# A change to a kernel

A Trainium2 kernel in raw Bass. Each change is traced through the code before it is run; then its result is given, and at the end why.

## The inputs

From the reference program:

~~~python
D_MODEL = 1024
BATCH = 1
SEQ = 512
DEPTH = 2
CHUNK = 64
N_A_LAYERS = DEPTH // 2
N_B_LAYERS = DEPTH - N_A_LAYERS
A_WIDTH = 2 * D_MODEL
A_GROUP_LEN = 128
A_HEAD_CH = 128
A_HEADS = A_WIDTH // A_HEAD_CH
B_HEAD_DIM = 64
B_HEADS = D_MODEL // B_HEAD_DIM
B_WIDTH = B_HEADS * B_HEAD_DIM
B_PREV_CHUNKS = 8
B_BAND = (B_PREV_CHUNKS + 1) * CHUNK
B_LEFT_PAD = B_PREV_CHUNKS * CHUNK
REL_CLIP = 256
N_REL = 2 * REL_CLIP + 1
EPS = 1e-6
NEG_INF = -1e30
DEPTH_2 = 1
HG_HEADS = 8
HG_DIM = 128
HG_WIDTH = HG_HEADS * HG_DIM
HG_CHUNK = 32
MLA_HEADS = 8
QK_NOPE = 128
QK_ROPE = 64
QK_DIM = QK_NOPE + QK_ROPE
V_DIM = 128
Q_LORA = 3 * D_MODEL // 8
KV_LORA = D_MODEL // 4
MLA_WIDTH = MLA_HEADS * V_DIM
Q_BLOCK = 128
ROPE_THETA = 10000.0
N_BRANCH = 2
IN_SPLITS = (HG_WIDTH, HG_WIDTH, HG_WIDTH, HG_WIDTH,
             Q_LORA, KV_LORA, QK_ROPE, MLA_WIDTH,
             N_BRANCH * D_MODEL)
IN_COLS = sum(IN_SPLITS)
_drawn_inputs = setup_inputs
def setup_inputs(seed=0):
    out = dict(first_inputs(seed))
    for name, value in second_inputs(seed + 1).items():
        if name != "x":
            out[name + "_2"] = value
    return out
def setup_inputs(seed=0):
    import zlib
    import numpy as np
    out = dict(_drawn_inputs(seed))
    spreads = {}
    factors = {'a_norm_g': 3.305,
     'a_ln_g': 8.0,
     'a_ln_b': 8.0,
     'kv_norm_g': 8.0,
     'b_norm_g': 8.0,
     'final_norm_g': 2.71,
     'norm_g_2': 5.962,
     'b_gate_2': 8.0,
     'lb_logits_2': 8.0,
     'hg_norm_g_2': 28.646,
     'q_a_g_2': 8.0,
     'kv_a_g_2': 8.0,
     'final_norm_g_2': 7.745}
    for name, (base, spread) in spreads.items():
        noise = np.random.default_rng([zlib.crc32(name.encode()), seed]).standard_normal(out[name].shape)
        drawn = base * np.exp(spread * noise) if base else spread * noise
        out[name] = __import__('jax').numpy.asarray(drawn.astype(out[name].dtype))
    for name, factor in factors.items():
        out[name] = (out[name] * factor).astype(out[name].dtype)
    return out
~~~

## The kernel

This version passes the check below. Parts that the changes do not touch are left out, as marked.

~~~python
from contextlib import ExitStack
import numpy as np
import concourse.bass as bass
from concourse import mybir
F32 = mybir.dt.float32
F32R = mybir.dt.float32r
U32 = mybir.dt.uint32
ALU = mybir.AluOpType
ACT = mybir.ActivationFunctionType
P = 128
S = 512
D = 1024
KT = D // P
TT = S // P
AW = 2048
AH = AW // P
BH, BD = 16, 64
PAIRS = BH // 2
RELX = 640
HH = 8
# ... lines 21 to 28 left out
NOPE, ROPE = 128, 64
EPS = 1e-6
NEG = -1e30
SLAB = 1024
LOOKAHEAD = 3
WIDE = {"uq": QL * 2 * P, "ukv": KL * 2 * P}
# ... lines 35 to 43 stand in the diff
    return order + [("w3", n) for n in range(KT)]
ORDER = slab_order()
NSLAB = len(ORDER)
AT = {slab: n for n, slab in enumerate(ORDER)}
def slab_width(n):
    return WIDE.get(ORDER[n][0], SLAB)
VEC, _at = {}, 0
# ... lines 51 to 53 left out
    VEC[_name] = _at
    _at += _cols
NVEC = _at
# ... lines 57 to 61 left out
class Steps:
    def __init__(self, sem, names, rounds=1, prime=0):
        self.sem, self.names, self.rounds, self.prime = sem, list(names), rounds, prime
        self.n, self.next = len(self.names), 0
        assert len(set(self.names)) == self.n
    def did(self, name):
        assert self.names[self.next % self.n] == name, (name, self.names[self.next % self.n])
        self.next += 1
        return self.sem
    def at(self, name, r=0):
        return (r + self.prime) * self.n + (self.names.index(name) + 1)
    def all(self):
        return (self.rounds + self.prime) * self.n
def build(nc, xt, w, vecs, ws, bs, relx, consts, masks_hg, masks_ml, xs, rel_tab, out):
    ctx = ExitStack()
    with ctx:
        def sb(name, shape, dt, where=ctx):
            return where.enter_context(nc.sbuf_tensor(name, shape, dt))
        def sem(name):
            return ctx.enter_context(nc.semaphore(name))
        vec = sb("vec", [P, NVEC], F32)
        cst = sb("cst", [P, 2 * P + 1], F32)
        ident, ones, eps = cst[:, 0:P], cst[:, P:2 * P], cst[:, 2 * P:2 * P + 1]
# ... lines 85 to 90 left out
        hhi = sb("hhi", [P, KT, S], F32R)
        hlo = sb("hlo", [P, KT, S], F32R)
# ... lines 93 to 95 left out
        yhi = sb("yhi", [P, AH, S], F32R)
        with ExitStack() as scope:
            sq0 = sb("sq0", [P, 2, S], F32, scope)
            acc0 = sb("acc0", [P, S], F32, scope)
            r0 = sb("r0", [P, 2, S], F32, scope)
# ... lines 101 to 106 stand in the diff
            nacc = sb("nacc", [P, S], F32, scope)
            nr = sb("nr", [P, 2, S], F32, scope)
# ... lines 109 to 114 stand in the diff
            stats = sb("stats", [P, TT, 4, 6], F32, scope)
            mv = sb("mv", [P, TT, 2], F32, scope)
# ... lines 117 to 141 left out
        with ExitStack() as scope:
            he = sb("he", [P, S], F32, scope)
            hf = sb("hf", [P, S], F32, scope)
# ... lines 145 to 149 left out
            hq = sb("hq", [P, S], F32, scope)
# ... lines 151 to 162 left out
            hst = sb("hst", [P, TT - 1, P], F32, scope)
            hsts = [sb(n, [P, TT - 1, P], F32R, scope) for n in ("hsthi", "hstlo")]
# ... lines 165 to 171 stand in the diff
            mkp = sb("mkp", [ROPE, 2, S], F32R, scope)
            mm = sb("mm", [P, 2, S], F32, scope)
            mt1 = sb("mt1", [P, 2, S], F32, scope)
            with ExitStack() as part:
                dsq = sb("dsq", [P, QL + KL, S], F32, part)
# ... lines 177 to 192 left out
        banks = ctx.enter_context(nc.psum_tensor("banks", [P, 8 * S], F32))
        bank = [banks[:, i * S:(i + 1) * S] for i in range(8)]
# ... lines 195 to 201 left out
        st_x, st_rel, st_out = sem("st_x"), sem("st_rel"), sem("st_out")
        all_steps = []
        def steps(name, names, rounds=1, prime=0):
            s = Steps(sem(name), names, rounds, prime)
            all_steps.append(s)
            return s
        def numbered(name, n):
            return [f"{name}{i}" for i in range(n)]
# ... lines 210 to 215 left out
        def norm_steps(name, n, cut, squares=False):
            v = ["mean", "inv"]
            for t in range(n + 1):
                v += [f"full{t}"] if t < n else []
                if t >= 1:
                    v += [f"lo{t - 1}"] if cut else [f"acc{t - 1}"] if squares else []
            a = ["root"] + (numbered("hi", n) if cut else numbered("sq", n) if squares else [])
            return steps(name + "_pe", ["ms"]), steps(name + "_act", a), steps(name + "_dve", v)
        n0 = (None, steps("n0_act", ["root"] + numbered("hi", KT)),
# ... lines 225 to 232 stand in the diff
        vaA = steps("va_act", ["root"])
        vaV = steps("va_dve", ["mask", "aggr", "eps", "inv", "shift"])
        uzP = steps("uz_pe", ["mix0", "mix1", "turn0", "turn1"], 8, prime=1)
        uzA = steps("uz_act", ["vhi", "whi", "u0", "u1", "mixed0", "mixed1", "z0", "z1"], 8, prime=1)
        uzV = steps("uz_dve", ["norm", "vlo", "wlo"] + [f"{n}{q}" for q in range(2)
# ... lines 238 to 244 left out
                               "p1"], 8, prime=1)
        auP = steps("au_pe", ["t1", "o0", "o1"], 8)
# ... lines 247 to 254 stand in the diff
        hpA = steps("hp_act", ["q", "f", "log", "eb", "en", "ed", "fac", "khi", "kohi", "qhi", "qbhi"], HH)
        hpV = steps("hp_dve", ["k", "b", "rest", "t12", "t03", "pairs", "mid", "three0", "three1", "four", "qin", "kin",
                               "kout", "two", "three", "kb", "qb", "klo", "kolo", "qlo", "qblo"], HH)
        htP = steps("ht_pe", ["kt", "diag", "cross", "u", "o"], HH)
        htA = steps("ht_act", ["z", "kthi", "shi", "sthi"], HH)
# ... lines 260 to 284 left out
        def col(name, i=0):
            return vec[:, bass.ds(VEC[name] + i, 1)]
        def f32(ap):
            return ap.bitcast(F32)
        block = ctx.enter_context(nc.Block())
        @block.sync
        def _(sp):
# ... lines 292 to 303 left out
        def _(pool):
            for n in range(NSLAB):
                width = slab_width(n)
                pool.wait_ge(hi_done, n + 1)
                nc.gpsimd.tensor_tensor(wlo[:, n % 4, 0:width], raw[:, n % 2, 0:width], f32(whi[:, n % 4, 0:width]),
                                        ALU.subtract).then_inc(lo_done, 1)
        @block.tensor
        def _(pe):
            prime(pe, [uzP])
            def mm3(dst, a, b, first, last):
# ... lines 314 to 323 stand in the diff
                    if k == KT - 1:
                        done.then_inc(slab_used, 1)
                    if between:
                        between(k)
            def norm(steps_, ready, value):
                pe.wait_ge(ready, value)
                nc.tensor.matmul(bank[7][:, :], ones, nacc[:, :], start=True,
                                 stop=True).then_inc(steps_[0].did("ms"), 1)
            h = (hhi, hlo)
            y_lower = (yhi[:, 0:KT, :], ylo[:, 0:KT, :])
            y_upper = (yhi[:, KT:AH, :], ylo[:, KT:AH, :])
# ... lines 335 to 340 left out
            def mean_squares():
                pe.wait_ge(proV.sem, proV.at(f"acc{KT - 1}"))
                pe.wait_ge(proV.sem, proV.at("bb"))
                for t in range(TT):
                    tok = nc.tensor.matmul(bank[4][:, t:t + 1], acc0[:, t * P:(t + 1) * P], ones[:, 0:1], start=True,
# ... lines 346 to 348 left out
            for r in range(4):
                for j in range(4):
# ... lines 351 to 357 left out
                        pe.wait_ge(proV.sem, proV.at("mean"))
                        pe.wait_ge(n0[2].sem, n0[2].at("mean"))
                    for k in (2 * j, 2 * j + 1):
                        if r == 0:
                            pe.wait_ge(proV.sem, proV.at(f"lo{k}"))
                        for t in range(TT):
# ... lines 364 to 367 left out
                            done = mm3(bank[4 * (r % 2) + t], a, b, k == 0, k == KT - 1)
                    done.then_inc(slab_used, 1)
            pe.wait_ge(n0[2].sem, n0[2].all())
            for i in range(0, 8):
# ... lines 372 to 380 left out
                for q in range(2):
                    pe.wait_ge(uzA.sem, uzA.at(f"mixed{q}", i - 1))
                    cols = slice(q * P, (q + 1) * P)
# ... lines 384 to 455 left out
            pe.wait_ge(auV.sem, auV.all())
            for m in range(KT):
# ... lines 458 to 478 stand in the diff
                    pe.wait_ge(htV.sem, htV.at("st3", s - 1))
                for t in range(TT - 1):
                    last = nc.tensor.transpose(bank[4][:, t * P:(t + 1) * P], hkb[:, t, :], ident)
                last.then_inc(htP.did("kt"), 1)
            def hg_diagonal(s, t):
                if t == 0:
                    pe.wait_ge(hpV.sem, hpV.at("qlo", s))
                    if s >= 1:
                        pe.wait_ge(htV.sem, htV.at("diag", s - 1))
                cols = slice(t * P, (t + 1) * P)
# ... lines 489 to 491 left out
            def hg_cross(s, t):
# ... lines 493 to 498 left out
                cols = slice(t * P, (t + 1) * P)
# ... lines 500 to 504 left out
                pe.wait_ge(hoA.sem, hoA.at("sq", u))
# ... lines 506 to 529 left out
            def hg_outputs(s, k):
# ... lines 531 to 533 left out
                cols = slice(t * P, (t + 1) * P)
                if t == 0:
                    pe.wait_ge(htV.sem, htV.at("slo", s))
                    if s >= 1:
                        pe.wait_ge(hoV.sem, hoV.at("norm", s - 1))
                last = mm3(bank[3][:, cols], [u[:, s, t, :] for u in hv], [u[:, cols] for u in hss], True, t == 0)
                if t >= 1:
                    if t == 1:
                        pe.wait_ge(htV.sem, htV.at("stlo", s))
                        pe.wait_ge(hpV.sem, hpV.at("qblo", s))
                    last = mm3(bank[3][:, cols], [u[:, t - 1, :] for u in hsts], [u[:, s % 2, t - 1, :] for u in hqbs],
# ... lines 545 to 551 stand in the diff
                                            lambda k: hg_outputs(s, k))
                if s < 0:
# ... lines 554 to 568 stand in the diff
            s = HH - 1
            pe.wait_ge(hpA.sem, hpA.at("q", s))
            slab("dn", 0, bank[1], h, between=lambda k: hg_scores(HH, k))
            pe.wait_ge(hpA.sem, hpA.at("f", s))
            slab("dn", 1, bank[0], h, between=lambda k: hg_updates(s, k))
# ... lines 574 to 582 left out
            pe.wait_ge(hoV.sem, hoV.at("norm", s))
# ... lines 584 to 593 left out
            def ml_round(r, par, project, stage):
# ... lines 595 to 614 left out
                if project:
# ... lines 616 to 622 left out
                    for t in range(TT):
                        cols = slice(t * P, (t + 1) * P)
# ... lines 625 to 629 left out
                if stage:
                    pe.wait_ge(mtV.sem, mtV.at("plo", s))
                    for k in range(TT):
                        cols = slice(k * P, (k + 1) * P)
# ... lines 634 to 636 left out
                if project:
                    pe.wait_ge(mpV.sem, mpV.at("klo", r))
                    for t, (b, c) in enumerate([(5, QW[2]), (6, 0), (5, 0), (4, 0)]):
                        cols = slice(t * P, (t + 1) * P)
# ... lines 641 to 665 left out
        def _(act):
# ... lines 667 to 670 left out
            def cut():
                n = next(cuts, None)
                if n is None:
                    return
                width = slab_width(n)
                act.wait_ge(raw_loaded[n % 2], 16 * (n // 2 + 1))
                if n >= 4:
                    act.wait_ge(slab_used, n - 3)
                nc.scalar.activation(whi[:, n % 4, 0:width], raw[:, n % 2, 0:width], ACT.Copy).then_inc(hi_done, 1)
            def used(name, i):
                act.wait_ge(slab_used, AT[name, i] + 1)
            def norm(steps_, outs, squares=False):
                _, a, v = steps_
                act.wait_ge(v.sem, v.at("inv"))
                nc.scalar.activation(nr[:, 0, :], nr[:, 1, :], ACT.Sqrt).then_inc(a.did("root"), 1)
                for t, o in enumerate(outs):
                    act.wait_ge(v.sem, v.at(f"full{t}"))
                    nc.scalar.activation(o, nfull[:, t % 3, :], ACT.Copy).then_inc(a.did(f"hi{t}"), 1)
                for t in range(KT if squares else 0):
                    act.wait_ge(v.sem, v.at(f"full{t}"))
                    if t >= 2:
                        act.wait_ge(v.sem, v.at(f"acc{t - 2}"))
                    nc.scalar.activation(nsq[:, t % 2, :], x[:, t, :], ACT.Square).then_inc(a.did(f"sq{t}"), 1)
            act.wait_ge(ld_vec, 32)
            for j in range(TT):
                cut()
                act.wait_ge(ld_x[j], 16)
                for t in (2 * j, 2 * j + 1):
                    nc.scalar.activation(yhi[:, KT + t, :], x0[:, t, :], ACT.Copy,
                                         scale=col("a_g", t)).then_inc(proA.did(f"hi{t}"), 1)
# ... lines 701 to 710 left out
            act.wait_ge(proV.sem, proV.at("inv"))
            nc.scalar.activation(rtok[:, 2, :], rtok[:, 1, :], ACT.Sqrt).then_inc(proA.did("tok"), 1)
            act.wait_ge(n0[2].sem, n0[2].at("inv"))
            nc.scalar.activation(r0[:, 0, :], r0[:, 1, :], ACT.Sqrt).then_inc(n0[1].did("root"), 1)
            act.wait_ge(proA.sem, proA.at("tok"))
            for r in range(4):
                for j in range(4):
                    if r or j:
                        cut()
                    if r in (1, 2):
                        k = 4 * (r - 1) + j
                        act.wait_ge(n0[2].sem, n0[2].at(f"full{k}"))
                        nc.scalar.activation(hhi[:, k, :], full0[:, k % 3, :], ACT.Copy).then_inc(n0[1].did(f"hi{k}"), 1)
                used("v", 4 * r + 3)
                for t in range(TT):
# ... lines 726 to 735 stand in the diff
            act.wait_ge(vaV.sem, vaV.at("inv"))
            nc.scalar.activation(rstd[:, 2, :], rstd[:, 1, :], ACT.Sqrt).then_inc(vaA.did("root"), 1)
            for i in range(0, 8):
                cut()
                act.wait_ge(uzV.sem, uzV.at("norm", i))
                act.wait_ge(uzP.sem, uzP.at("mix1", i - 1))
                nc.scalar.activation(vhi[:, :, :], vraw[:, :, bass.ds(i * 2 * P, 2 * P)],
                                     ACT.Copy).then_inc(uzA.did("vhi"), 1)
                act.wait_ge(ld_wt, 32 * i + 32)
                nc.scalar.activation(wthi[:, :, :], wt[:, :, :], ACT.Copy).then_inc(uzA.did("whi"), 1)
# ... lines 746 to 762 left out
            act.wait_ge(uzV.sem, uzV.all())
            act.dma_start(x[:, :, :], xt).then_inc(ld_x1, 16)
            for i in range(0, 4):
                for q in range(2):
# ... lines 767 to 769 left out
                    nc.scalar.activation(nsq[:, q, :], x[:, bass.ds(2 * i + q, 1), :],
                                         ACT.Square).then_inc(w1A.did(f"sq{q}"), 1)
            norm(nb, [hhi[:, t, :] for t in range(KT)] + [yhi[:, KT + t, :] for t in range(KT)])
            def table(q, head):
# ... lines 774 to 780 stand in the diff
            def exps(i, q):
                act.wait_ge(atV.sem, atV.at(f"neg{q}", i))
                for t in range(TT):
                    row = sc[:, q, QO[t]:QO[t] + QW[t]]
# ... lines 785 to 791 stand in the diff
                    e = nc.scalar.activation(phi[:, q, c:c + n], bank[2 + 3 * q + b][:, 0:n], ACT.Copy)
                e.then_inc(done.did(f"phi{q}"), 1)
            def at_round(i, project, stage):
                s = i - 1
                if project:
                    cut()
                    used("ak", i)
                    nc.scalar.activation(khi[:, :], bank[0][:, :], ACT.Copy).then_inc(atA.did("khi"), 1)
# ... lines 800 to 824 left out
            def squares(a, v):
                for m in range(KT):
                    cut()
                    if m:
                        sq(a, v, m - 1)
                sq(a, v, KT - 1)
            def sq(a, v, m):
                act.wait_ge(v.sem, v.at(f"x{m}"))
# ... lines 833 to 853 stand in the diff
                act.wait_ge(htP.sem, htP.at("o", u))
                nc.scalar.activation(ho[:, 0, :], bank[3], ACT.Square).then_inc(hoA.did("sq"), 1)
                act.wait_ge(hoP.sem, hoP.at("ms", u))
                nc.scalar.activation(ho[:, 1, :], bank[6], ACT.Ln, bias=eps, scale=1.0 / P).then_inc(hoA.did("ln"), 1)
                act.wait_ge(hoA.sem, hoA.at("ln", u))
                nc.scalar.activation(ho[:, 1, :], ho[:, 1, :], ACT.Exp, scale=-0.5).then_inc(hoA.did("root"), 1)
            def hg_silu_z(s):
# ... lines 861 to 863 left out
                nc.scalar.activation(hz[:, s % 2, :], bank[2], ACT.Silu).then_inc(htA.did("z"), 1)
# ... lines 865 to 882 left out
            def hg_query(r):
                used("hq", r)
                if r >= 1:
                    act.wait_ge(hpV.sem, hpV.at("qin", r - 1))
                nc.scalar.activation(hq[:, :], bank[1], ACT.Silu).then_inc(hpA.did("q"), 1)
            def hg_forget(r):
                used("hf", r)
                if r >= 1:
                    act.wait_ge(hpV.sem, hpV.at("k", r - 1))
                nc.scalar.activation(he[:, :], bank[0], ACT.Sigmoid).then_inc(hpA.did("f"), 1)
                act.preload_act_table_set("natural_log_exp_and_others")
                act.wait_ge(hpA.sem, hpA.at("f", r))
                nc.scalar.activation(hf[:, :], he[:, :], ACT.Ln, bias=lb[:, 2, r:r + 1],
                                     scale=lb[:, 3, r:r + 1]).then_inc(hpA.did("log"), 1)
            def hg_decays(r):
                act.wait_ge(hpV.sem, hpV.at("b", r))
                nc.scalar.activation(heb[:, :], hb[:, :], ACT.Exp).then_inc(hpA.did("eb"), 1)
                nc.scalar.activation(hen[:, :], hb[:, :], ACT.Exp, scale=-1.0).then_inc(hpA.did("en"), 1)
                act.wait_ge(hpV.sem, hpV.at("rest", r))
                nc.scalar.activation(hd[:, :], hd[:, :], ACT.Exp).then_inc(hpA.did("ed"), 1)
                act.wait_ge(hpV.sem, hpV.at("four", r))
                nc.scalar.activation(hfac[:, :, 1:11], hx[:, :, 1:11], ACT.Exp).then_inc(hpA.did("fac"), 1)
            def hg_halves(r):
                if r >= 1:
                    act.wait_ge(htP.sem, htP.at("cross", r - 1))
                act.wait_ge(hpV.sem, hpV.at("kin", r))
                nc.scalar.activation(hks[0][:, :], hen[:, :], ACT.Copy).then_inc(hpA.did("khi"), 1)
                act.wait_ge(hpV.sem, hpV.at("kout", r))
                nc.scalar.activation(hkos[0][:, :], hd[:, :], ACT.Copy).then_inc(hpA.did("kohi"), 1)
                act.wait_ge(hpV.sem, hpV.at("three", r))
# ... lines 913 to 920 stand in the diff
                if u >= 0:
                    hg_root(u)
                cut()
# ... lines 924 to 927 left out
                if s >= 0:
# ... lines 929 to 938 stand in the diff
                        hg_states(s)
                    if u >= 0:
                        cut()
                    hg_decays(r)
                    hg_halves(r)
# ... lines 944 to 1004 left out
                act.wait_ge(mgV.sem, mgV.at("lo", i - 1))
# ... lines 1006 to 1015 left out
        def _(dve):
            V = nc.vector
            prime(dve, [uzV, w1V, atV, auV, mpV, mtV, mgV])
            def used(name, i):
                dve.wait_ge(slab_used, AT[name, i] + 1)
            def norm(steps_, outs, gains, width=D, squares=False, whole=False):
                p, a, v = steps_
                dve.wait_ge(p.sem, p.at("ms"))
                V.tensor_scalar(nr[:, 0, :], bank[7][:, :], 1.0 / width, EPS, ALU.mult,
                                ALU.add).then_inc(v.did("mean"), 1)
                dve.wait_ge(v.sem, v.at("mean"))
                V.reciprocal(nr[:, 1, :], nr[:, 0, :]).then_inc(v.did("inv"), 1)
                dve.wait_ge(a.sem, a.at("root"))
                n = len(gains)
                for t in range(n + 1):
                    if t < n:
                        if not whole and t >= 3:
                            dve.wait_ge(v.sem, v.at(f"lo{t - 3}"))
                        o = x[:, t, :] if whole else nfull[:, t % 3, :]
                        V.scalar_tensor_tensor(o, x[:, t % KT, :], gains[t], nr[:, 0, :], ALU.mult,
                                               ALU.mult).then_inc(v.did(f"full{t}"), 1)
                    if t >= 1 and not whole:
                        dve.wait_ge(a.sem, a.at(f"hi{t - 1}"))
                        V.tensor_tensor(outs[1][t - 1], nfull[:, (t - 1) % 3, :], f32(outs[0][t - 1]),
                                        ALU.subtract).then_inc(v.did(f"lo{t - 1}"), 1)
                    if t >= 1 and squares:
                        dve.wait_ge(a.sem, a.at(f"sq{t - 1}"))
                        add_square(v, t - 1)
# ... lines 1044 to 1049 left out
            def cols(name, n, first=0):
                return [vec[:, VEC[name] + first + t:VEC[name] + first + t + 1] for t in range(n)]
            h_tiles = [[u[:, t, :] for t in range(KT)] for u in (hhi, hlo)]
# ... lines 1053 to 1074 left out
            for n in range(AH):
                last = V.scalar_tensor_tensor(bb[:, n, :], bank[4 + n // 4][:, (n % 4) * P:(n % 4 + 1) * P],
                                              cols("ln_b", 1, n)[0], bb[:, n, :], ALU.mult, ALU.add)
            last.then_inc(proV.did("bb"), 1)
            dve.wait_ge(proP.sem, proP.at("tok"))
            V.tensor_scalar(rtok[:, 0, :], bank[4][:, 0:TT], 1.0 / D, EPS, ALU.mult, ALU.add).then_inc(proV.did("mean"), 1)
            dve.wait_ge(proV.sem, proV.at("mean"))
            V.reciprocal(rtok[:, 1, :], rtok[:, 0, :]).then_inc(proV.did("inv"), 1)
            dve.wait_ge(proP.sem, proP.at("ms"))
            V.tensor_scalar(r0[:, 0, :], bank[5], 1.0 / D, EPS, ALU.mult, ALU.add).then_inc(n0[2].did("mean"), 1)
            dve.wait_ge(n0[2].sem, n0[2].at("mean"))
# ... lines 1086 to 1099 left out
            dve.wait_ge(n0[1].sem, n0[1].at("root"))
# ... lines 1101 to 1120 left out
            V.tensor_scalar(rstd[:, 0, :], mv[:, :, 1], EPS, None, ALU.add).then_inc(vaV.did("eps"), 1)
            dve.wait_ge(vaV.sem, vaV.at("eps"))
            V.reciprocal(rstd[:, 1, :], rstd[:, 0, :]).then_inc(vaV.did("inv"), 1)
            dve.wait_ge(vaA.sem, vaA.at("root"))
# ... lines 1125 to 1127 left out
            for i in range(0, 8):
                dve.wait_ge(uzV.sem, uzV.at("ylo1", i - 1))
                for t in range(TT):
                    part = vraw[:, t, bass.ds(i * 2 * P, 2 * P)]
                    last = V.tensor_scalar(part, part, rstd[:, 2, t:t + 1], rstd[:, 3, t:t + 1], ALU.mult, ALU.add)
                last.then_inc(uzV.did("norm"), 1)
                dve.wait_ge(uzV.sem, uzV.at("norm", i))
# ... lines 1135 to 1160 left out
            dve.wait_ge(w1Z.sem, w1Z.at("zero"))
# ... lines 1162 to 1197 left out
            def transposed(q, ready, done, i):
                dve.wait_ge(ready.sem, ready.at(f"phi{q}", i))
                for b, c, n in ((0, 0, KW[0]), (1, KW[0], KW[1]), (2, KW[0] + KW[1], KW[2] + KW[3])):
                    last = V.tensor_tensor(plo[:, q, c:c + n], bank[2 + 3 * q + b][:, 0:n], f32(phi[:, q, c:c + n]),
                                           ALU.subtract)
                last.then_inc(done.did(f"plo{q}"), 1)
            def at_round(i, project, stage):
                s = i - 1
                dve.wait_ge(atV.sem, atV.at("p1", i - 1))
                dve.wait_ge(auV.sem, auV.at("ylo", s - 1))
# ... lines 1208 to 1226 left out
                    V.tensor_copy(yh, y1).then_inc(auV.did("yhi"), 1)
                    dve.wait_ge(auV.sem, auV.at("yhi", s))
                    V.tensor_tensor(ylo[:, bass.ds(s, 1), :], y1, f32(yh), ALU.subtract).then_inc(auV.did("ylo"), 1)
                if project:
# ... lines 1231 to 1235 left out
                    V.tensor_tensor(avlo[:, :, :], bank[0][:, :].rearrange("p (t v) -> p t v", v=P), f32(avhi[:, :, :]),
                                    ALU.subtract).then_inc(atV.did("vlo"), 1)
# ... lines 1238 to 1242 left out
            def residual(a, v, name):
                V.memset(nacc[:, :], 0.0).then_inc(v.did("zero"), 1)
                for m in range(KT):
                    used(name, m)
# ... lines 1247 to 1256 stand in the diff
                return ap.rearrange("p (b c i) -> p b c i", c=HB, i=HC)
            def spread(ap, shape):
                return ap.to_broadcast([P, *shape])
            def hg_finish(u):
                dve.wait_ge(hoA.sem, hoA.at("root", u))
                V.scalar_tensor_tensor(ho[:, 0, :], bank[3], cols("hg_g", 1)[0], ho[:, 1, :], ALU.mult,
                                       ALU.mult).then_inc(hoV.did("norm"), 1)
                dve.wait_ge(hoV.sem, hoV.at("norm", u))
                V.tensor_tensor(ho[:, 0, :], ho[:, 0, :], hz[:, u % 2, :], ALU.mult).then_inc(hoV.did("y"), 1)
                dve.wait_ge(hoV.sem, hoV.at("y", u))
                V.tensor_copy(yhi[:, u, :], ho[:, 0, :]).then_inc(hoV.did("yhi"), 1)
                dve.wait_ge(hoV.sem, hoV.at("yhi", u))
                V.tensor_tensor(ylo[:, u, :], ho[:, 0, :], f32(yhi[:, u, :]), ALU.subtract).then_inc(hoV.did("ylo"), 1)
# ... lines 1270 to 1273 left out
                dve.wait_ge(htP.sem, htP.at("diag", s))
# ... lines 1275 to 1294 left out
            def hg_project(r):
# ... lines 1296 to 1336 left out
                V.tensor_tensor(hks[1][:, :], hen[:, :], f32(hks[0][:, :]), ALU.subtract).then_inc(hpV.did("klo"), 1)
                dve.wait_ge(hpA.sem, hpA.at("kohi", r))
                V.tensor_tensor(hkos[1][:, :], hd[:, :], f32(hkos[0][:, :]), ALU.subtract).then_inc(hpV.did("kolo"), 1)
                dve.wait_ge(hpA.sem, hpA.at("qhi", r))
                V.tensor_tensor(hqxs[1][:, :, :], hqx[:, :, :], f32(hqxs[0][:, :, :]),
                                ALU.subtract).then_inc(hpV.did("qlo"), 1)
# ... lines 1343 to 1359 stand in the diff
                if r >= 2:
                    hg_finish(r - 2)
# ... lines 1362 to 1367 stand in the diff
            def rotate(steps_, src, names, r=0):
# ... lines 1369 to 1371 left out
                V.tensor_tensor(mt1[0:ROPE, 0, :], mt1[0:ROPE, 0, :], mt1[0:ROPE, 1, :], ALU.add).then_inc(steps_.did(names[2]), 1)
# ... lines 1373 to 1392 left out
            def ml_round(r, par, project, stage):
                s = r - 1
                dve.wait_ge(mpV.sem, mpV.at("p", r - 1))
                dve.wait_ge(mtV.sem, mtV.at("ylo", s - 1))
# ... lines 1397 to 1401 left out
                if stage:
                    dve.wait_ge(mtA.sem, mtA.at("phi", s))
                    for b, c, n in ((4, 0, KW[0]), (5, KW[0], KW[1]), (6, KW[0] + KW[1], KW[2] + KW[3])):
                        last = V.tensor_tensor(mpl[:, c:c + n], bank[b][:, 0:n], f32(mph[:, c:c + n]), ALU.subtract)
# ... lines 1406 to 1420 left out
                    V.tensor_copy(yh, y1).then_inc(mtV.did("yhi"), 1)
                    dve.wait_ge(mtV.sem, mtV.at("yhi", s))
                    V.tensor_tensor(ylo[:, bass.ds(s + KT, 1), :], y1, f32(yh), ALU.subtract).then_inc(mtV.did("ylo"), 1)
# ... lines 1424 to 1435 left out
                    dve.wait_ge(mpV.sem, mpV.at("inv", r))
# ... lines 1437 to 1447 left out
                dve.wait_ge(mgV.sem, mgV.at("lo", i - 1))
# ... lines 1449 to 1457 left out
                V.tensor_copy(gh, mga[:, 0:1, :]).then_inc(mgV.did("hi"), 1)
                dve.wait_ge(mgV.sem, mgV.at("hi", i))
                V.tensor_tensor(mgl[:, bass.ds(i, 1), :], mga[:, 0:1, :], f32(gh), ALU.subtract).then_inc(mgV.did("lo"), 1)
# ... lines 1461 to 1475 left out
def _weights(i):
# ... lines 1477 to 1483 left out
    hq, hf, hi, hz, cq, ckv, kr, mz, gl = np.split(wi, cuts, axis=1)
# ... lines 1485 to 1500 left out
def _tables():
# ... lines 1502 to 1509 left out
    inv = f(10000.0) ** (-np.arange(0, ROPE, 2, dtype=f) / f(ROPE))
# ... lines 1511 to 1514 left out
def kernel(**inputs):
# ... lines 1516 to 1524 left out
    arrays = {
# ... lines 1526 to 1530 left out
        "relx": np.pad(rel, ((0, 0), (255, 0)), mode="edge")[:, :RELX],
        "consts": consts, "masks_hg": masks_hg, "masks_ml": masks_ml,
    }
    arrays = {n: np.ascontiguousarray(a) for n, a in arrays.items()}
# ... lines 1535 to 1541 stand in the diff
    return np.asarray(r.results[0]["out"]).reshape(D, S).T.reshape(1, S, D)
~~~

## The check

Each version is built for the chip and then run in the instruction-level simulator with its race detector on. The run must end, and the outputs must be finite and agree with the reference within bounds. A version can fail by a data race, a semaphore race, a deadlock, NaN or inf, wrong values, a read of memory that it has not written, or a refusal by the build. The simulator fills memory that was never written with NaN and refuses most reads of bytes that still belong to an earlier tile.

## Change 1, to the kernel above

~~~diff
--- before.py
+++ after.py
@@ -35,9 +35,10 @@
 def slab_order():
     order = [("v", n) for n in range(16)] + [("uz", n) for n in range(32)] + [("w1", n) for n in range(16)]
     order += [(name, h) for h in range(PAIRS) for name in ("ak", "aq", "av", "az")]
-    order += [("w2", n) for n in range(KT)] + [("hv", n) for n in range(KT)]
+    order += [("w2", n) for n in range(KT)] + [("hv", n) for n in range(TT)]
     for h in range(HH):
-        order += [("hq", h), ("hf", h)] + ([("mz", h - 2)] if h >= 2 else []) + [("hz", h)]
+        order += [("hq", h), ("hf", h)] + ([("mz", h - 2)] if h >= 2 else [])
+        order += ([("hv", TT + n) for n in range(TT)] if h == 0 else []) + [("hz", h)]
     order += [("dn", 0), ("dn", 1), ("mz", HH - 2), ("dn", 2), ("dn", 3), ("dn", 4), ("mz", HH - 1), ("dn", 5)]
     order += [(name, h) for h in range(MH) for name in ("uq", "ukv")]
     order += [(name, m) for m in range(KT) for name in ("g0", "g1", "pa", "pb")]
@@ -101,6 +102,8 @@
             full0 = sb("full0", [P, 3, S], F32, scope)
         ylo = sb("ylo", [P, AH, S], F32R)
         rtok = sb("rtok", [P, 3, TT], F32)
+        rt2 = sb("rt2", [P, 8, TT], F32)
+        g12 = sb("g12", [P, KT], F32)
         with ExitStack() as scope:
             x = sb("x", [P, KT, S], F32, scope)
             nsq = sb("nsq", [P, 2, S], F32, scope)
@@ -109,6 +112,11 @@
             nfull = sb("nfull", [P, 3, S], F32, scope)
             bb = sb("bb", [P, AH, P], F32, scope)
             wt_all = sb("wt_all", [P, AH, P], F32, scope)
+        with ExitStack() as scope:
+            sb("room_x", [P, KT + 8, S], F32, scope)
+            nsqb = sb("nsqb", [P, 2, S], F32, scope)
+            naccb = sb("naccb", [P, S], F32, scope)
+            diag = sb("diag", [P, 2, S], F32, scope)
         with ExitStack() as scope:
             vraw = sb("vraw", [P, TT, AW], F32, scope)
             sb("room_bb", [P, AH, P], F32, scope)
@@ -165,7 +173,7 @@
             hz = sb("hz", [P, 2, S], F32, scope)
             ho = sb("ho", [P, 2, S], F32, scope)
             hm = sb("hm", [P, S + P + CROSS], F32, scope)
-        hv = [u[:, KT:AH, :].rearrange("p h (t v) -> p h t v", v=P) for u in (yhi, ylo)]
+        hv = [u[:, 0:KT, :].rearrange("p h (t v) -> p h t v", v=P) for u in (yhi, ylo)]
         with ExitStack() as scope:
             lhi = sb("lhi", [P, QL + KL, S], F32R, scope)
             llo = sb("llo", [P, QL + KL, S], F32R, scope)
@@ -225,8 +233,11 @@
               steps("n0_dve", ["mean", "inv", "full0"]
                     + [name for k in range(1, KT) for name in (f"full{k}", f"lo{k - 1}")] + [f"lo{KT - 1}"]))
         nb = norm_steps("nb", 2 * KT, True)
-        nf = norm_steps("nf", KT, False, True)
-        n2 = norm_steps("n2", KT, True)
+        n2P = steps("n2_pe", ["tok", "wide"])
+        n2A = steps("n2_act", ["root"] + numbered("hi", KT))
+        n2V = steps("n2_dve", ["mean", "inv", "part", "eps", "inv2", "both", "diag", "full0"]
+                    + [name for k in range(1, KT) for name in (f"full{k}", f"lo{k - 1}")] + [f"lo{KT - 1}"]
+                    + numbered("x", KT))
         n3 = norm_steps("n3", KT, False)
         vA = steps("v_act", numbered("gelu", TT), 4)
         vV = steps("v_dve", numbered("stats", TT), 4)
@@ -247,8 +258,8 @@
         auA = steps("au_act", ["phi1"], 8)
         auV = steps("au_dve", ["plo1", "y0", "y1", "yhi", "ylo"], 8, prime=1)
         atM = steps("at_mask", ["mask"])
-        w2A = steps("w2_act", numbered("sq", KT))
-        w2V = steps("w2_dve", ["zero"] + [f"{n}{m}" for m in range(KT) for n in ("x", "acc")])
+        w2A = steps("w2_act", [f"{n}{m}" for m in range(KT) for n in ("hi", "sq", "sqg")])
+        w2V = steps("w2_dve", ["gain"] + [f"{n}{m}" for m in range(KT) for n in ("x", "lo", "acc", "accg")])
         hvP = steps("hv_pe", numbered("v", TT - 1), 2)
         hvA = steps("hv_act", numbered("hi", TT), 2)
         hvV = steps("hv_dve", numbered("lo", TT), 2)
@@ -314,10 +325,12 @@
                 nc.tensor.matmul(dst, a[0], b[0], start=first, stop=False)
                 nc.tensor.matmul(dst, a[1], b[0], start=False, stop=False)
                 return nc.tensor.matmul(dst, a[0], b[1], start=False, stop=last)
-            def slab(name, i, dst, rhs, first=True, last=True, between=None):
+            def slab(name, i, dst, rhs, first=True, last=True, between=None, tiles=None):
                 n = AT[name, i]
                 pe.wait_ge(lo_done, n + 1)
                 for k in range(KT):
+                    if tiles:
+                        pe.wait_ge(tiles.sem, tiles.at(f"lo{k}"))
                     a = [t[:, n % 4, k * P:(k + 1) * P] for t in (whi, wlo)]
                     b = [t[:, k, :] for t in rhs]
                     done = mm3(dst[:, :], a, b, first and k == 0, last and k == KT - 1)
@@ -458,21 +471,37 @@
                 if m >= 4:
                     pe.wait_ge(w2V.sem, w2V.at(f"x{m - 4}"))
                 slab("w2", m, bank[m % 4], y_lower)
-            norm(nf, w2V.sem, w2V.all())
-            norm(n2, nf[2].sem, nf[2].all())
-            for half in range(2):
+            def values(half):
                 for j in range(4):
                     n = AT["hv", 4 * half + j]
                     pe.wait_ge(lo_done, n + 1)
+                    if half == 0 and j == 1:
+                        token_factors()
                     for k in (2 * j, 2 * j + 1):
-                        pe.wait_ge(n2[2].sem, n2[2].at(f"lo{k}"))
+                        if half == 0:
+                            pe.wait_ge(w2V.sem, w2V.at(f"lo{k}"))
                         for t in range(TT):
-                            a = [u[:, k, t * P:(t + 1) * P] for u in h]
+                            if half == 1 and k == 0:
+                                pe.wait_ge(hvV.sem, hvV.at(f"lo{t}", 0))
+                            a = [u[:, k, t * P:(t + 1) * P] for u in y_upper]
                             b = [u[:, n % 4, (k % 2) * S:(k % 2 + 1) * S] for u in (whi, wlo)]
-                            done = mm3(bank[4 * half + t], a, b, k == 0, k == KT - 1)
+                            done = mm3(bank[4 + t], a, b, k == 0, k == KT - 1)
                             if k == KT - 1 and t < TT - 1:
                                 done.then_inc(hvP.did(f"v{t}"), 1)
                     done.then_inc(slab_used, 1)
+                    if half == 0 and j == 1:
+                        pe.wait_ge(n2V.sem, n2V.at("diag"))
+                        for g in range(2):
+                            wide = nc.tensor.matmul(bank[3 - g], ones, diag[:, g, :], start=True, stop=True)
+                        wide.then_inc(n2P.did("wide"), 1)
+            def token_factors():
+                pe.wait_ge(w2V.sem, w2V.all())
+                for g, acc in enumerate((nacc, naccb)):
+                    for t in range(TT):
+                        tok = nc.tensor.matmul(bank[0][:, g * TT + t:g * TT + t + 1], acc[:, t * P:(t + 1) * P],
+                                               ones[:, 0:1], start=True, stop=True)
+                tok.then_inc(n2P.did("tok"), 1)
+            values(0)
             def hg_keys(s):
                 pe.wait_ge(hpV.sem, hpV.at("kb", s))
                 if s >= 1:
@@ -545,7 +574,6 @@
                                False, True)
                 if t == TT - 1:
                     last.then_inc(htP.did("o"), 1)
-            pe.wait_ge(hvV.sem, hvV.at("lo3", 0))
             for r in range(HH):
                 s, u = r - 1, r - 2
                 scores, updates, outputs = (lambda k: hg_scores(r, k), lambda k: hg_updates(s, k),
@@ -554,15 +582,19 @@
                     scores = updates = outputs = None
                 if r >= 1:
                     pe.wait_ge(hpA.sem, hpA.at("q", r - 1))
-                slab("hq", r, bank[1], h, between=scores)
+                if r == 1:
+                    pe.wait_ge(hvV.sem, hvV.all())
+                slab("hq", r, bank[1], h, between=scores, tiles=n2V if r == 0 else None)
                 if r >= 1:
                     pe.wait_ge(hpA.sem, hpA.at("f", r - 1))
-                if r == 1:
-                    pe.wait_ge(hvV.sem, hvV.all())
                 slab("hf", r, bank[0], h, between=updates)
                 if u >= 0:
                     pe.wait_ge(htV.sem, htV.at("far", s))
                     slab("mz", u, bank[7], h)
+                if r == 0:
+                    values(1)
+                if r == 0:
+                    pe.wait_ge(n2V.sem, n2V.all())
                 if r >= 1:
                     pe.wait_ge(htA.sem, htA.at("z", s))
                 slab("hz", r, bank[2], h, between=outputs)
@@ -726,10 +758,8 @@
                     nc.scalar.activation(vraw[:, t, r * S:(r + 1) * S], bank[4 * (r % 2) + t], ACT.Gelu_apprx_tanh,
                                          scale=rtok[:, 2, t:t + 1]).then_inc(vA.did(f"gelu{t}"), 1)
                 if r == 0:
-                    act.dma_start(rel_tab[0:BH, :, :], bass.AP(relx.tensor, P - 1,
+                    act.dma_start(rel_tab, bass.AP(relx.tensor, P - 1,
                                                               [[RELX, BH], [-1, P], [1, S]])).then_inc(st_rel, 16)
-                    act.dma_start(rel_tab[BH:BH + 2, :, :], bass.AP(relx.tensor, P - 1,
-                                                                    [[RELX, 2], [-1, P], [1, S]])).then_inc(st_rel, 16)
             act.wait_ge(vaV.sem, vaV.at("mask"))
             act.dma_start(wt[0:64, :, :], ws[0:64, 0:2, :]).then_inc(ld_wt, 16)
             act.dma_start(wt[64:P, :, 64:P], ws[64:P, 0:2, 64:P]).then_inc(ld_wt, 16)
@@ -774,7 +804,7 @@
                 rows = rel_tab[bass.ds(head, 1), :, :].rearrange("a p c -> p (a c)")
                 act.dma_start(tab[:, q, 0:S - BD], rows[:, 0:S - BD]).then_inc(ld_tab[q], 16)
                 act.dma_start(tab[BD:P, q, S - BD:S], rows[BD:P, S - BD:S]).then_inc(ld_tab[q], 16)
-            act.wait_ge(st_rel, 32)
+            act.wait_ge(st_rel, 16)
             act.wait_ge(w1V.sem, w1V.all())
             table(0, 0)
             table(1, 1)
@@ -785,7 +815,8 @@
                     e = nc.scalar.activation(row, row, ACT.Exp, bias=sm[:, q, 1, t:t + 1],
                                              accum_out=sm[:, q, 2, t:t + 1])
                 e.then_inc(atA.did(f"exp{q}"), 1)
-                table(q, 2 * i + 2 + q)
+                if i < PAIRS - 1:
+                    table(q, 2 * i + 2 + q)
             def transposed(q, ready, done, i):
                 act.wait_ge(ready.sem, ready.at(f"t{q}", i))
                 for b, c, n in ((0, 0, KW[0]), (1, KW[0], KW[1]), (2, KW[0] + KW[1], KW[2] + KW[3])):
@@ -833,21 +864,39 @@
                 if m >= 2:
                     act.wait_ge(v.sem, v.at(f"acc{m - 2}"))
                 nc.scalar.activation(nsq[:, m % 2, :], x[:, m, :], ACT.Square).then_inc(a.did(f"sq{m}"), 1)
-            squares(w2A, w2V)
-            norm(nf, [], squares=True)
-            act.dma_start(xs, x[:, :, :]).then_inc(st_x, 16)
-            norm(n2, [hhi[:, t, :] for t in range(KT)])
-            for half in range(2):
-                for _ in range(4):
-                    cut()
+            for m in range(KT):
+                cut()
+                act.wait_ge(w2V.sem, w2V.at(f"x{m}"))
+                nc.scalar.activation(yhi[:, KT + m, :], x[:, m, :], ACT.Copy,
+                                     scale=g12[:, m:m + 1]).then_inc(w2A.did(f"hi{m}"), 1)
+                if m >= 2:
+                    act.wait_ge(w2V.sem, w2V.at(f"acc{m - 2}"))
+                nc.scalar.activation(nsq[:, m % 2, :], x[:, m, :], ACT.Square).then_inc(w2A.did(f"sq{m}"), 1)
+                if m >= 2:
+                    act.wait_ge(w2V.sem, w2V.at(f"accg{m - 2}"))
+                nc.scalar.activation(nsqb[:, m % 2, :], x[:, m, :], ACT.Square,
+                                     scale=col("fin1", m)).then_inc(w2A.did(f"sqg{m}"), 1)
+            def hg_values(half):
                 for t in range(TT):
                     if t < TT - 1:
                         act.wait_ge(hvP.sem, hvP.at(f"v{t}", half))
                     else:
                         used("hv", 4 * half + 3)
                     nc.scalar.activation(hv[0][:, 4 * half:4 * half + 4, t, :],
-                                         bank[4 * half + t].rearrange("p (h v) -> p h v", v=P),
-                                         ACT.Copy).then_inc(hvA.did(f"hi{t}"), 1)
+                                         bank[4 + t].rearrange("p (h v) -> p h v", v=P), ACT.Copy,
+                                         scale=rt2[:, 6, t:t + 1]).then_inc(hvA.did(f"hi{t}"), 1)
+            cut()
+            act.wait_ge(n2V.sem, n2V.at("both"))
+            nc.scalar.activation(rt2[:, 6:8, :], rt2[:, 4:6, :], ACT.Sqrt).then_inc(n2A.did("root"), 1)
+            cut()
+            for k in range(KT):
+                act.wait_ge(n2V.sem, n2V.at(f"full{k}"))
+                nc.scalar.activation(hhi[:, k, :], nfull[:, k % 3, :], ACT.Copy).then_inc(n2A.did(f"hi{k}"), 1)
+                if k in (3, 7):
+                    cut()
+            hg_values(0)
+            act.wait_ge(n2V.sem, n2V.all())
+            act.dma_start(xs, x[:, :, :]).then_inc(st_x, 16)
             def hg_root(u):
                 if u >= 1:
                     act.wait_ge(hoV.sem, hoV.at("ylo", u - 1))
@@ -913,8 +962,6 @@
                 nc.scalar.activation(hqxs[0][:, :, :], hqx[:, :, :], ACT.Copy).then_inc(hpA.did("qhi"), 1)
                 act.wait_ge(hpV.sem, hpV.at("qb", r))
                 nc.scalar.activation(hqbs[0][:, r % 2, :, :], hqb[:, :, :], ACT.Copy).then_inc(hpA.did("qbhi"), 1)
-            act.wait_ge(st_x, 16)
-            act.wait_ge(n2[2].sem, n2[2].all())
             act.dma_start(hm[:, :], masks_hg).then_inc(ld_hm, 16)
             for r in range(HH + 1):
                 s, u = r - 1, r - 2
@@ -929,10 +976,21 @@
                     hg_keys(s)
                     cut()
                     hg_scores(s)
-                if r < HH:
+                if r == 0:
+                    act.wait_ge(st_x, 16)
+                    hg_query(0)
+                    cut()
+                    hg_forget(0)
+                    cut()
+                    hg_decays(0)
+                    cut()
+                    hg_halves(0)
+                    cut()
+                    hg_values(1)
+                    cut()
+                    cut()
+                elif r < HH:
                     hg_query(r)
-                    if s < 0:
-                        cut()
                     cut()
                     hg_forget(r)
                     if s >= 0:
@@ -1247,10 +1305,61 @@
                     V.tensor_tensor(x[:, m, :], x[:, m, :], bank[m % 4][:, :], ALU.add).then_inc(v.did(f"x{m}"), 1)
                     dve.wait_ge(a.sem, a.at(f"sq{m}"))
                     add_square(v, m)
-            residual(w2A, w2V, "w2")
-            norm(nf, None, cols("fin1", KT), squares=True, whole=True)
-            dve.wait_ge(nf[2].sem, nf[2].all())
-            norm(n2, h_tiles, cols("n2_g", KT))
+            V.tensor_tensor(g12[:, :], vec[:, VEC["fin1"]:VEC["fin1"] + KT], vec[:, VEC["n2_g"]:VEC["n2_g"] + KT],
+                            ALU.mult).then_inc(w2V.did("gain"), 1)
+            for m in range(KT):
+                used("w2", m)
+                V.tensor_tensor(x[:, m, :], x[:, m, :], bank[m % 4], ALU.add).then_inc(w2V.did(f"x{m}"), 1)
+                dve.wait_ge(w2A.sem, w2A.at(f"hi{m}"))
+                V.scalar_tensor_tensor(ylo[:, KT + m, :], x[:, m, :], g12[:, m:m + 1], f32(yhi[:, KT + m, :]), ALU.mult,
+                                       ALU.subtract).then_inc(w2V.did(f"lo{m}"), 1)
+                for acc, sq, name in ((nacc, nsq, "acc"), (naccb, nsqb, "accg")):
+                    dve.wait_ge(w2A.sem, w2A.at(("sq" if name == "acc" else "sqg") + str(m)))
+                    if m == 0:
+                        V.tensor_copy(acc[:, :], sq[:, 0, :]).then_inc(w2V.did(f"{name}0"), 1)
+                    else:
+                        dve.wait_ge(w2V.sem, w2V.at(f"{name}{m - 1}"))
+                        V.tensor_tensor(acc[:, :], acc[:, :], sq[:, m % 2, :], ALU.add).then_inc(w2V.did(f"{name}{m}"), 1)
+            dve.wait_ge(n2P.sem, n2P.at("tok"))
+            V.tensor_scalar(rt2[:, 0, :], bank[0][:, 0:TT], 1.0 / D, EPS, ALU.mult, ALU.add).then_inc(n2V.did("mean"), 1)
+            dve.wait_ge(n2V.sem, n2V.at("mean"))
+            V.reciprocal(rt2[:, 5, :], rt2[:, 0, :]).then_inc(n2V.did("inv"), 1)
+            dve.wait_ge(n2V.sem, n2V.at("inv"))
+            V.scalar_tensor_tensor(rt2[:, 1, :], bank[0][:, TT:2 * TT], 1.0 / D, rt2[:, 5, :], ALU.mult,
+                                   ALU.mult).then_inc(n2V.did("part"), 1)
+            dve.wait_ge(n2V.sem, n2V.at("part"))
+            V.tensor_scalar(rt2[:, 2, :], rt2[:, 1, :], 1.0, EPS, ALU.mult, ALU.add).then_inc(n2V.did("eps"), 1)
+            dve.wait_ge(n2V.sem, n2V.at("eps"))
+            V.reciprocal(rt2[:, 3, :], rt2[:, 2, :]).then_inc(n2V.did("inv2"), 1)
+            dve.wait_ge(n2V.sem, n2V.at("inv2"))
+            V.tensor_tensor(rt2[:, 4, :], rt2[:, 3, :], rt2[:, 5, :], ALU.mult).then_inc(n2V.did("both"), 1)
+            dve.wait_ge(n2A.sem, n2A.at("root"))
+            V.tensor_tensor(diag[:, :, :].rearrange("p g (t n) -> p (g t) n", n=P),
+                            ident.unsqueeze(1).to_broadcast([P, 2 * TT, P]),
+                            rt2[:, 6:8, :].rearrange("p g t -> p (g t)").unsqueeze(2).to_broadcast([P, 2 * TT, P]),
+                            ALU.mult).then_inc(n2V.did("diag"), 1)
+            dve.wait_ge(n2P.sem, n2P.at("wide"))
+            for k in range(KT + 1):
+                if k < KT:
+                    if k >= 3:
+                        dve.wait_ge(n2V.sem, n2V.at(f"lo{k - 3}"))
+                    V.scalar_tensor_tensor(nfull[:, k % 3, :], x[:, k, :], g12[:, k:k + 1], bank[3], ALU.mult,
+                                           ALU.mult).then_inc(n2V.did(f"full{k}"), 1)
+                if k >= 1:
+                    dve.wait_ge(n2A.sem, n2A.at(f"hi{k - 1}"))
+                    V.tensor_tensor(hlo[:, k - 1, :], nfull[:, (k - 1) % 3, :], f32(hhi[:, k - 1, :]),
+                                    ALU.subtract).then_inc(n2V.did(f"lo{k - 1}"), 1)
+            def hg_values(half):
+                for t in range(TT):
+                    dve.wait_ge(hvA.sem, hvA.at(f"hi{t}", half))
+                    heads = slice(4 * half, 4 * half + 4)
+                    V.scalar_tensor_tensor(hv[1][:, heads, t, :], bank[4 + t].rearrange("p (h v) -> p h v", v=P),
+                                           rt2[:, 6, t:t + 1], f32(hv[0][:, heads, t, :]), ALU.mult,
+                                           ALU.subtract).then_inc(hvV.did(f"lo{t}"), 1)
+            hg_values(0)
+            for k in range(KT):
+                V.scalar_tensor_tensor(x[:, k, :], x[:, k, :], cols("fin1", KT)[k], bank[2], ALU.mult,
+                                       ALU.mult).then_inc(n2V.did(f"x{k}"), 1)
             def blocks(ap):
                 return ap.rearrange("p (b t) -> p b t", t=P)
             def chunks(ap):
@@ -1343,17 +1452,10 @@
                 dve.wait_ge(hpA.sem, hpA.at("qbhi", r))
                 V.tensor_tensor(hqbs[1][:, r % 2, :, :], hqb[:, :, :], f32(hqbs[0][:, r % 2, :, :]),
                                 ALU.subtract).then_inc(hpV.did("qblo"), 1)
-            for half in range(2):
-                for t in range(TT):
-                    dve.wait_ge(hvA.sem, hvA.at(f"hi{t}", half))
-                    heads = slice(4 * half, 4 * half + 4)
-                    V.tensor_tensor(hv[1][:, heads, t, :], bank[4 * half + t].rearrange("p (h v) -> p h v", v=P),
-                                    f32(hv[0][:, heads, t, :]), ALU.subtract).then_inc(hvV.did(f"lo{t}"), 1)
-            dve.wait_ge(n2[2].sem, n2[2].all())
-            dve.wait_ge(n2[1].sem, n2[1].all())
             V.memset(hs[:, :], 0.0).then_inc(hzV.did("zero"), 1)
             V.memset(hfac[:, :, 0:1], 1.0).then_inc(hzV.did("one0"), 1)
             V.memset(hfac[:, :, 11:12], 1.0).then_inc(hzV.did("one1"), 1)
+            dve.wait_ge(st_x, 16)
             dve.wait_ge(ld_hm, 16)
             dve.wait_ge(hzV.sem, hzV.all())
             for r in range(HH):
@@ -1362,6 +1464,8 @@
                 if r >= 1:
                     hg_stage(r - 1)
                 hg_project(r)
+                if r == 0:
+                    hg_values(1)
             hg_finish(HH - 2)
             hg_stage(HH - 1)
             hg_finish(HH - 1)
@@ -1535,7 +1639,7 @@
     nc = _bacc.Bacc("TRN2", target_bir_lowering=False, num_devices=1)
     args = [nc.dram_tensor(n, a.shape, F32, kind="ExternalInput").ap() for n, a in arrays.items()]
     args.append(nc.dram_tensor("x_kept", (P, KT, S), F32, kind="Internal").ap())
-    args.append(nc.dram_tensor("rel_tab", (BH + 2, P, S), F32, kind="Internal").ap())
+    args.append(nc.dram_tensor("rel_tab", (BH, P, S), F32, kind="Internal").ap())
     args.append(nc.dram_tensor("out", (KT, P, S), F32, kind="ExternalOutput").ap())
     build(nc, *args)
     r = _run(nc, [arrays], core_ids=[0])
~~~

### Trace

1. Hunks in order.
   - Slab order: hv0..3 come before hq0 and hf0; hv4..7 go between hf0 and hz0.
   - SBUF: `rt2` 128 B and `g12` 32 B per partition. A new scope holds `nsqb`, `naccb` and `diag` above `room_x`.
   - `hv` moves from y slots 8..15 to slots 0..7.
   - Steps: `nf` and `n2` become `n2P`/`n2A`/`n2V`; `w2A`/`w2V` get new step lists.
   - PE: `slab` gains `tiles`; `values(half)` uses banks 4..7; `token_factors` uses bank 0; the wide matmuls use banks 3 and 2; `values(1)` and some waits sit in r == 0.
   - ACT: one `rel_tab` DMA, no last `table`, new w2 loop, `hg_values`, store to `xs`, r == 0 branch.
   - DVE: gain, residual, token factors, full/lo, `hg_values`, x; a `st_x` wait after the memsets.
   - DRAM `rel_tab` has BH planes.

2. Arithmetic. The old chain is x·fin1·r1, then ·n2_g·r2. New: `rt2[5]` = 1/(mean x²+eps) = r1². "part" is mean (fin1·x)²·r1², since `sqg` is Square with `scale=col("fin1", m)`. `rt2[3]` is r2², and `rt2[4]` is r1²r2². Sqrt of rows 4:6 gives row 6 = r1r2 and row 7 = r1. `bank[3 - g]` puts r1r2 in bank 3, used by full with `g12`, and r1 in bank 2, used by x with fin1. Both agree. Token t·128+p sits at partition p, column t in `tok`, in `rt2` and in the value banks, so the per-partition scale is right. Column n of ones.T @ diag is r[n].

3. Step names. DVE issues full0; full1, lo0; ...; full7, lo6; lo7; x0..x7, as `n2V` lists. `w2V` is gain, then x, lo, acc, accg per m, as the loop issues them. `w2A` is hi, sq, sqg. `hvP` v0..v2 run twice. No `did` assertion trips.

4. Can the cuts deadlock? By the prologue four cuts precede v0, then 15 follow for 16 slabs, so the lead is 3, provided the left-out parts cut once per slab. Call hv0 a. The w2 loop at m = 5, 6, 7 cuts a, a+1, a+2. The next `cut()` is a+3 and needs w2_7 used. Then ACT waits "both", which needs tok; PE reaches `token_factors` once hv0 is done and hv1 is in `wlo`, both cut already. After root, the cut of a+4 (hq0) needs a used. At k = 3, a+5 needs a+1 used, and that increment precedes PE's wait on "diag". At k = 7, a+6 needs a+2, whose cut was made at m = 7.

5. Round 0: the top cut a+7 needs a+3. After the query, a+8 needs hq0; after forget, a+9 needs hf0. After decays, a+10 needs hv4, whose PE waits are `hvV` half 0, finished earlier. After halves, a+11 needs hv5. `hg_values(1)` waits for hv7, cut already. Then a+12 needs hv6 and a+13 needs hv7. Round 1's top cut a+14 needs hz0, whose new wait `n2V.all()` is met before ACT enters the loop. That is 7 cuts for 7 slabs, lead 3 again.

6. DVE in that round: `hg_project(0)` waits for "qbhi", issued in `hg_halves(0)` before ACT's `hg_values(1)`. DVE's `hg_values(1)` follows the project. PE at r == 1 waits `hvV.all()`, which nothing in round 1 feeds. No cycle.

7. PSUM. Bank 0: tok follows `w2V.all()`, so x4's read is over; hf0 overwrites it after hq0, whose `tiles` wait reaches lo7, later than "part". Banks 2 and 3 are written after the same `w2V.all()`. hz0 writes bank 2 after `n2V.all()`, x7 included. Bank 1 takes hq0 after x5. Banks 4..7, half 1: `hvV.at(f"lo{t}", 0)` before the first matmul at each t, and DVE's lo follows ACT's hi. Bank 4's next printed user, the key transpose, is at r >= 1, behind `hvV.all()`. The eight tok matmuls each set start in one bank; the Trainium skill (PSUM page) says this clears written bits, not data, and none of the eight accumulates, so all columns survive.

8. y slots. Half 0 writes slots 0..3 after w2 stopped reading `y_lower`: `hvP` v0 follows all w2 matmuls, and MATMULs complete in program order (the Trainium skill, TensorE page). Does `hg_finish(u)`, writing `yhi[:, u, :]`, destroy live values? Slot u is head u's own values. Its readers are updates and outputs of s = u, and finish follows root, then "ms", then "sq", then `htP` "o" of u, the last output matmul; head u+1 reads slot u+1. Slots 8..15 keep x·g12 until `values(1)`. The writes `yhi[:, KT + m]` come after x{m}, hence after the attention matmuls.

9. Overlaid SBUF. x 16, nsq 4, nacc 2, nr 4 and nfull 6 KiB total 32 KiB, the size of `room_x`; so `nsqb`, `naccb` and `diag` sit at 32..42 KiB over attention buffers. The last table loads would have landed late in that era; `if i < PAIRS - 1` ends them at i = 6 with heads 14 and 15, matching BH planes and the `st_rel` count 16.

10. Does the mask DMA into `hm`, now issued without `st_x`, hit x while it is being stored? Printed tensors before `hm` are he, hf, hq (6 KiB), hst and hsts (4.5 KiB), hz and ho (8 KiB), 18.5 KiB at least, past x's 16 KiB if both scopes start at one base. Whatever the layout, nsq, nacc, nfull, naccb and diag are finished: ACT has waited `n2V.all()`, which follows "wide" and lo7.

11. Do the memsets of `hs` and `hfac` hit x before DVE's `st_x` wait? Their offsets are left out. In the earlier kernel they waited for `n2` only, with the x store already issued and no `st_x` wait on DVE, so an overlap would have raced there too; relative layout is unchanged. The old owners nsq, nacc, naccb and diag close by "wide". ACT's `hg_query(0)` stands behind `act.wait_ge(st_x, 16)`, and project behind DVE's.

12. Same-engine hazards. `g12` is read by DVE at lo0 after hi0, which follows x0 and gain. acc waits the previous acc; `nsq` and `nsqb` reuse waits acc and accg m-2. full{k} waits lo{k-3}, which waited hi{k-3}. Each rt2 stage waits the one before. x{k} is written after full{k} and after the `hvA` waits.

13. Operands. "part", full, x and hv lo each take one PSUM tensor, legal for VectorE. All start at partition 0. F32R targets are written by ACT or DVE as F32R; `diag` and `ones` are F32. The packing of weight slabs and whether a name such as "room_x" recurs stand in left-out lines.

14. Weighing: no fault found. The riskiest new access is `values(1)` rewriting banks 4..7 and feeding slots shared with `hg_finish`; `hvV.at(f"lo{t}", 0)` closes the banks, and the "o", "sq", "root" chain the slots. Unseen layout lines leave some doubt. A pass is expected.

Verdict before the run: it passes the check (chance of passing: 80 in 100).

### Result

The version passed the check. It also gave the right result on a Trainium2 chip.

## Why change 1 passed

A near version failed with a data race:

~~~text
PsumBankConflict: PSUM bank conflict (core 0): PE WRITE(banks) and the earlier DVE READ(banks) both use PSUM bank 4, partitions 0-31, and nothing orders them: the earlier instruction is DVE instruction #703 and engine PE is only synchronized with DVE instructions through #698.
[cut]
~~~

From that version to this one:

~~~diff
--- before.py
+++ after.py
@@ -583,9 +583,9 @@
                 if r >= 1:
                     pe.wait_ge(hpA.sem, hpA.at("q", r - 1))
+                if r == 1:
+                    pe.wait_ge(hvV.sem, hvV.all())
                 slab("hq", r, bank[1], h, between=scores, tiles=n2V if r == 0 else None)
                 if r >= 1:
                     pe.wait_ge(hpA.sem, hpA.at("f", r - 1))
-                if r == 1:
-                    pe.wait_ge(hvV.sem, hvV.all())
                 slab("hf", r, bank[0], h, between=updates)
                 if u >= 0:
~~~

The change puts both halves of the values in `bank[4 + t]` and moves the DVE's second read, `hg_values(1)`, behind `hg_project(0)`. The place that could break is round 1: the PE writes the key transposes to `bank[4]`, likely from `scores` inside slab `hq` (the body that calls `hg_keys` is left out).

The PE's printed wait for them, `hpV.at("kb", s)`, comes from `hg_project(0)`. DVE issues that step before it reads bank 4 for half 1, so the wait says nothing about that read.

`pe.wait_ge(hvV.sem, hvV.all())` before `slab("hq", r, ...)` at r == 1 closes it: the last `lo3` is done before any round-1 PE write.

The near version had that wait after the slab. Its message fits: PE WRITE and earlier DVE READ #703 on bank 4, with PE synchronized only through #698. #703 is likely the half-1 `lo0`; the message does not name it.

In the earlier kernel the wait also stood after the slab, and was safe: DVE read both halves before `hg_project(0)`, so "kb" implied them.

The rule is the message's, and the Trainium skill's PSUM page agrees: two engines on one bank and quadrant need a semaphore. The near version on a chip: not run.

The trace in hindsight. Step 7 decided it: the key transpose into bank 4 is "behind `hvV.all()`", the exact wait the near version had too late. Step 14 names the entry guard `lo{t}` of half 0 as closing the banks, and omits this exit guard.

Step 11 is false in "waited for `n2` only": before those memsets the old DVE also waited on `hvA` `hi0`..`hi3` for both halves. No printed DVE wait on `st_x` existed, so its conclusion stands.

Recounted: 7 cuts for 7 slabs, 32 KiB, 10 KiB, 18.5 KiB agree.

Steps 4, 8, 9, 10 and 11 rested partly on left-out lines: earlier cuts, `hg_updates`, scope layout. The pass settles the layout doubts for this program.

To carry over. When a change moves one engine's PSUM reads later in its own queue, recheck each later writer of that bank: a wait on an earlier step of that queue no longer covers the reads, so a wait that covers them, such as one on the reads themselves or on a later compute step of that queue, must stand before the first write, including writes issued inside a `between` callback.
